# A change to a kernel

A Trainium2 kernel in raw Bass. Each change is traced through the code before it is run; then its result is given, and at the end why.

## The inputs

From the reference program:

~~~python
D_MODEL = 1024
BATCH = 1
SEQ = 2048
DEPTH = 1
DEC_BATCH = 8
DEC_SEQ = 1
PAST_LEN = 8192
PAGE_SIZE = 128
HEAD_DIM = 64
BLOCK = 128
POOL_WINDOWS = (2, 4, 8, 16)
N_POOL_GROUPS = 4
POOL_GROUP = D_MODEL // 16
W_POOL = N_POOL_GROUPS * POOL_GROUP
POOL_BUF = 15
DIL_CONFIGS = ((128, 1), (512, 4), (2048, 16))
DIL_MAX = 2048
N_HEADS_DIL = 6
W_DIL = N_HEADS_DIL * HEAD_DIM
W_CONV = D_MODEL // 4
CONV_WIDTH = 3
CONV_BUF = CONV_WIDTH - 1
N_HEADS_SWA = 4
N_KV_SWA = 2
GQA_GROUP = N_HEADS_SWA // N_KV_SWA
W_SWA = N_HEADS_SWA * HEAD_DIM
W_SWA_KV = N_KV_SWA * HEAD_DIM
SWA_WINDOW = 128
D_MIX = W_POOL + W_DIL + W_CONV + W_SWA
PROJ_SIZES = (W_POOL, W_POOL,
              W_DIL, W_DIL, W_DIL, W_DIL,
              W_CONV, W_CONV, W_CONV, W_CONV,
              W_SWA, W_SWA_KV, W_SWA_KV, W_SWA)
D_PROJ = 2 * W_POOL + 4 * W_DIL + 4 * W_CONV + 2 * W_SWA + 2 * W_SWA_KV
RMS_EPS = 1e-6
kernel_name = "hymba_pool_dilated_conv_swa_step"
def setup_inputs(seed: int = 0) -> dict:
    key = jax.random.key(seed)
    ks = jax.random.split(key, 24)
    f32 = jnp.float32
    wb = min(DIL_MAX, PAST_LEN)
    wd = min(SWA_WINDOW, PAST_LEN)
    nrm = lambda k, shape, s=1.0: jax.random.normal(k, shape, f32) * s
    return {
        "x_prompt": nrm(ks[0], (BATCH, SEQ, D_MODEL)),
        "x_sample": nrm(ks[1], (DEC_BATCH, DEC_SEQ, D_MODEL)),
        "c_prompt": nrm(ks[2], (BATCH, D_MODEL)),
        "c_sample": nrm(ks[3], (DEC_BATCH, D_MODEL)),
        "state_pool": nrm(ks[4], (DEPTH, DEC_BATCH, POOL_BUF, W_POOL)),
        "cache_dil_k": nrm(ks[5], (DEPTH, DEC_BATCH, wb, N_HEADS_DIL, HEAD_DIM)),
        "cache_dil_v": nrm(ks[6], (DEPTH, DEC_BATCH, wb, N_HEADS_DIL, HEAD_DIM)),
        "state_conv": nrm(ks[7], (DEPTH, DEC_BATCH, CONV_BUF, W_CONV)),
        "cache_swa_k": nrm(ks[8], (DEPTH, DEC_BATCH, wd, N_KV_SWA, HEAD_DIM)),
        "cache_swa_v": nrm(ks[9], (DEPTH, DEC_BATCH, wd, N_KV_SWA, HEAD_DIM)),
        "norm_g": 1.0 + nrm(ks[10], (DEPTH, D_MODEL), 0.02),
        "w_ada": nrm(ks[11], (DEPTH, D_MODEL, 3 * D_MODEL), 0.5 * D_MODEL ** -0.5),
        "b_ada": nrm(ks[12], (DEPTH, 3 * D_MODEL), 0.02),
        "w_in": nrm(ks[13], (DEPTH, D_MODEL, D_PROJ), D_MODEL ** -0.5),
        "w_pool": nrm(ks[14], (DEPTH, N_POOL_GROUPS, POOL_GROUP, POOL_GROUP), POOL_GROUP ** -0.5),
        "pool_scale": 1.0 + nrm(ks[15], (DEPTH, W_POOL), 0.1),
        "conv_w": nrm(ks[16], (DEPTH, CONV_WIDTH, W_CONV), CONV_WIDTH ** -0.5),
        "swa_sink": nrm(ks[17], (DEPTH, N_HEADS_SWA), 0.5),
        "w_out": nrm(ks[18], (DEPTH, D_MIX, D_MODEL), D_MIX ** -0.5),
        "final_g": 1.0 + nrm(ks[19], (D_MODEL,), 0.02),
    }
def setup_inputs(seed=0):
    import zlib
    import numpy as np
    out = dict(_drawn_inputs(seed))
    spreads = {}
    factors = {'cache_swa_k': 3.026, 'pool_scale': 6.838, 'swa_sink': 8.0, 'final_g': 2.839}
    for name, (base, spread) in spreads.items():
        noise = np.random.default_rng([zlib.crc32(name.encode()), seed]).standard_normal(out[name].shape)
        drawn = base * np.exp(spread * noise) if base else spread * noise
        out[name] = __import__('jax').numpy.asarray(drawn.astype(out[name].dtype))
    for name, factor in factors.items():
        out[name] = (out[name] * factor).astype(out[name].dtype)
    return out
~~~

## The kernel

This version passes the check below. Parts that the changes do not touch are left out, as marked.

~~~python
import math
from contextlib import ExitStack
import numpy as np
import concourse.bass as bass
from concourse import mybir
from concourse.alu_op_type import AluOpType as ALU
F32 = mybir.dt.float32
F32R = mybir.dt.float32r
ACT = mybir.ActivationFunctionType
AX = mybir.AxisListType
P = 128
D = 1024
KD = D // P
T = 2048
NS = 8
# ... lines 16 to 20 left out
Y = 9
# ... lines 22 to 27 left out
CH = 256
HALO = 16
C_ID, C_OFF, C_SELP, C_SLD, C_SLS, C_INVW, C_RCF, C_DB, C_SB, C_NEW, C_EPS, C_M6, C_S6, C_M4, C_S4, C_END = np.cumsum(
    [0, 128, 256, 128, 6, 4, 2, 32, 18, 4, 8, 1, 6, 8, 4, 8]).tolist()
def constants():
# ... lines 33 to 40 left out
    for t in range(2):
        for half in range(2):
            w = (2, 4, 8, 16)[2 * t + half]
            rows = slice(64 * half, 64 * half + 64)
# ... lines 45 to 49 left out
    for h in range(NHS):
        c[:, C_SB + h] = -np.float32(SLOPE_S[h]) * (128 - p)
# ... lines 52 to 58 left out
def build_program(nc, x_prompt, x_sample, c_t, w_ada, b_ada, norm_g, w_tiles, const, pool_w, pool_scale,
                  conv_w, sink, sink_rows, w_out, final_g, dil_kc, dil_vc, swa_kc, swa_vc, pool_state,
# ... lines 61 to 63 left out
    with ExitStack() as ctx:
# ... lines 65 to 67 left out
        class Plan:
            def __init__(self, at):
                self.at = at
            def put(self, name, shape, dtype=F32):
                size = int(np.prod(shape[1:])) * 4
                t = nc.alloc_sbuf_tensor_at(name, shape, dtype, offset=self.at)
                self.at = (self.at + size + 31) // 32 * 32
                assert self.at <= base + arena_bytes, name
                return t
# ... lines 77 to 81 left out
        gate_dram = scratch("gate_dram", [Y, P, T])
# ... lines 83 to 89 left out
        keep = Plan(base)
        consts = keep.put("consts", [P, C_END])
        mod_gate = keep.put("mod_gate", [NS + 1, D])
# ... lines 93 to 106 left out
        b_gate_at = keep.at
        b_gate = keep.put("b_gate", [NS + 1, D])
        ident = consts[:, C_ID:C_ID + P]
        eps = consts[:, C_EPS:C_EPS + 1]
        h_at = keep.at
        h_bytes = KD * TT * 4
        w_at = h_at + 2 * h_bytes
        slot_at = w_at + 6 * D * 4
        SLOT = TT * 4
        assert slot_at + 5 * SLOT <= base + arena_bytes
        h_hi = Plan(h_at).put("h_hi", [P, KD, TT], F32R)
        h_lo = Plan(h_at + h_bytes).put("h_lo", [P, KD, TT], F32R)
        h_f32 = Plan(h_at + h_bytes).put("h_f32", [P, KD, TT])
        wp = Plan(w_at)
# ... lines 121 to 123 left out
        main = [Plan(slot_at + (1 - b) * SLOT).put(f"main{b}", [P, TT]) for b in range(2)]
        main_hi = [Plan(slot_at + (1 - b) * SLOT).put(f"main_hi{b}", [P, TT], F32R) for b in range(2)]
        main_lo = [Plan(slot_at + (3 - b) * SLOT).put(f"main_lo{b}", [P, TT], F32R) for b in range(2)]
        k_nat = Plan(slot_at + 4 * SLOT).put("k_nat", [P, TT])
        ada_w = Plan(h_at).put("ada_w", [P, 4, KD, 512])
        xp_ = Plan(slot_at)
        x_in = [xp_.put(f"x_in{i}", [P, D]) for i in range(4)]
        junk = Plan(slot_at + 2 * SLOT).put("junk", [P, D])
        b_mod = Plan(slot_at + 3 * SLOT).put("b_mod", [NS + 1, 2 * D])
        mod_sb = Plan(slot_at + 4 * SLOT).put("mod_sb", [NS + 1, 2 * D])
        gate_w = [Plan(slot_at + (2 + b) * SLOT).put(f"gate_w{b}", [P, KD, 256]) for b in range(2)]
        cp = Plan(slot_at + 2 * SLOT)
# ... lines 136 to 144 left out
        assert cp.at <= slot_at + 5 * SLOT
        kv_nat = [Plan(b_gate_at + 2048 * b).put(f"kv_nat{b}", [P, 4, P]) for b in range(2)]
        ap_ = Plan(h_at)
        q_st, kh_st, kl_st = ([[ap_.put(f"{n}0{h}", [P, T], F32R) for h in range(2)]] for n in ("q_st", "kh_st", "kl_st"))
        v_dil = [ap_.put(f"v_dil{c}", [P, 16, P]) for c in range(3)]
        logits_at = ap_.at
# ... lines 151 to 154 left out
        logits_end = ap_.at
        ap_.put("dec_ps_place", [P, 136])
        swa_at = ap_.at
# ... lines 158 to 161 left out
        assert ap_.at <= w_at
# ... lines 163 to 165 left out
        zp = Plan(w_at)
        zn = zp.put("zn", [NS, len(ZN_TILES) * P])
        tail_rows = zp.put("tail_rows", [15, 512])
        assert zp.at <= w_at + 3 * 4096
        op = Plan(swa_at)
        wo_hi = op.put("wo_hi", [P, Y, D], F32R)
        assert op.at <= w_at
        bp = Plan(w_at)
        wo_lo = bp.put("wo_lo", [P, Y, D], F32R)
        raw_at = bp.at
        wo_raw = [bp.put(f"wo_raw{b}", [P, D]) for b in range(2)]
        attention_at = bp.at
        bias_swa = bp.put("bias_swa", [P, 2, 256])
        dec_at = bp.at
        assert slot_at + 2 * SLOT <= attention_at
        bp = Plan(slot_at + 3 * SLOT)
        table_at = bp.at
        bias_dil = bp.put("bias_dil", [P, 3, 2, 256])
        o_st = [bp.put(f"o_st{b}", [P, 4, 132]) for b in range(4)]
        table_end = bp.at
        sink_now = bp.put("sink_now", [P, 2])
        op = Plan(h_at)
        y_hi = [op.put(f"y_hi{b}", [P, Y, P], F32R) for b in range(2)]
        y_lo = [op.put(f"y_lo{b}", [P, Y, P], F32R) for b in range(2)]
        mix_in = [op.put(f"mix_in{b}", [P, 3, 3, 132]) for b in range(2)]
        swa_in = [op.put(f"swa_in{b}", [P, 2, 132]) for b in range(2)]
        x_res = [op.put(f"x_res{b}", [P, D]) for b in range(2)]
        gates = [op.put(f"gates{b}", [P, 5, P]) for b in range(2)]
        o_mix = op.put("o_mix", [P, 640])
        resid = [op.put(f"resid{b}", [P, D]) for b in range(2)]
        gate_all = op.put("gate_all", [P, D])
        y_t = [op.put(f"y_t{b}", [P, Y, P]) for b in range(2)]
        y_out = [op.put(f"y_out{b}", [P, D]) for b in range(2)]
        final_g_sb = op.put("final_g_sb", [P, D])
        junk_o = op.put("junk_o", [P, D])
# ... lines 201 to 203 left out
        ys_hi = op.put("ys_hi", [P, Y, NS], F32R)
        ys_lo = op.put("ys_lo", [P, Y, NS], F32R)
        assert op.at <= swa_at
        psum = ctx.enter_context(nc.psum_tensor("psum", [P, 8, 512], F32))
# ... lines 208 to 234 left out
        lo_stored = [sem(f"lo_stored{b}") for b in range(2)]
# ... lines 236 to 262 left out
        wo_loaded = [sem(f"wo_loaded{b}") for b in range(2)]
        wo_hi_ready = sem("wo_hi_ready")
        wo_split = sem("wo_split")
# ... lines 266 to 294 left out
        dec_s_ready = sem("dec_s_ready")
# ... lines 296 to 303 left out
        dec_pv = sem("dec_pv")
# ... lines 305 to 351 left out
        def attention_qk(eng, kind, p, c0, c1, done):
            qt = 4 + p if kind == 0 else 7 + p
            for h in range(2):
# ... lines 355 to 359 left out
                for part, st in ((0, kh_st), (1, kl_st)):
                    for half in (slice(0, 64), slice(64, 128)):
                        eng.dma_start(st[kind][h][half, c0:c1].bitcast(F32), k[part, :, c0:c1]).then_inc(done, 16)
# ... lines 363 to 401 left out
            def v(self, h, back):
                if self.kind:
                    return v_swa[:, self.i - back, :]
                return v_dil[self.c][:, self.i - back, 64 * h:64 * h + 64]
            def bias(self, h):
                t = bias_swa[:, h, :] if self.kind else bias_dil[:, self.c, h, :]
                return t if self.full else t[:, P:256]
            def cols(self):
                return slice(0, 256) if self.full else slice(self.own, self.own + P)
            def halves(self):
                return ((0, 1), (P, 0)) if self.full else ((self.own, 0),)
        units = [Unit(0, c, i) for c in range(3) for i in range(16)] + [Unit(1, 0, i) for i in range(16)]
        def rounds(eng, body):
# ... lines 415 to 420 stand in the diff
            d = DILATIONS[c]
            rows = cache[b] if isinstance(b, int) else cache[bass.ds(b, 1)].rearrange("a t e -> (a t) e")
            return rows[2048 - P * d:2048, :].rearrange("(p r) e -> r p e", r=d)[0]
        def out_load(eng, j, b):
            rows = bass.ds(P * j, P)
            eng.dma_start(mix_in[b][:], mix_dram[:, rows, :, :].rearrange("c q j w -> q c j w")).then_inc(tile_in[b], 16)
            eng.dma_start(swa_in[b][:], swa_mix_dram[rows, :, :]).then_inc(tile_in[b], 16)
        def gates_load(eng, j, b):
            rows = bass.ds(P * j, P)
            eng.dma_start(gates[b][:], gate_dram[4:Y, :, rows].rearrange("m p t -> p m t")).then_inc(gates_in[b], 16)
            eng.dma_start(y_t[b][:, 0:4, :], yac_dram[:, :, rows].rearrange("m p t -> p m t")).then_inc(gates_in[b], 16)
        def res_load(eng, j, b):
            eng.dma_start(x_res[b][:], x_prompt[bass.ds(P * j, P), :]).then_inc(x_again[b], 16)
# ... lines 434 to 439 left out
        dp = Plan(w_at)
# ... lines 441 to 449 left out
        assert dp.at <= attention_at, (dp.at, attention_at)
        dec_p = bp.put("dec_p", [48, 408])
        dp = Plan(dec_at)
        dec_s = dp.put("dec_s", [P, 3, 48])
        dec_s4 = dp.put("dec_s4", [24, 48])
        dec_ss = dp.put("dec_ss", [P, 32])
        dec_ss4 = dp.put("dec_ss4", [NS, 32])
        dec_red = dp.put("dec_red", [P, 3, 6])
        dec_own = dp.put("dec_own", [24, 6])
        dec_sown = dp.put("dec_sown", [NS, 4])
        dec_pt4 = dp.put("dec_pt4", [24, 48])
        dec_pst4 = dp.put("dec_pst4", [NS, 32])
        sink_col = dp.put("sink_col", [32, 1])
        dec_small = dp.put("dec_small", [P, 16])
# ... lines 464 to 473 stand in the diff
        assert dp.at <= b_gate_at + 4096 and ap_.at + 1536 <= w_at
        dp = Plan(table_at)
        dec_vn = dp.put("dec_vn", [24, 384])
        dec_svn = dp.put("dec_svn", [NS, P])
        dec_m6 = dp.put("dec_m6", [48, 6, 64])
        dec_m4 = dp.put("dec_m4", [96, 4, 64])[64:96]
        dec_state = dp.put("dec_state", [P, 2, NS, 15])
        dec_conv = dp.put("dec_conv", [P, 2, NS, 2])
        dec_g = dp.put("dec_g", [P, Y, NS])
        dec_y = dp.put("dec_y", [P, Y, NS])
        dec_a = dp.put("dec_a", [P, 2, NS])
        dec_b = dp.put("dec_b", [P, 2, NS])
        dec_x = dp.put("dec_x", [NS, D])
        dec_fg = dp.put("dec_fg", [NS, D])
        assert dp.at <= table_end, (dp.at, table_end)
        dec_r = Plan(raw_at).put("dec_r", [NS, D])
        dec_junk = Plan(raw_at + 4096).put("dec_junk", [NS, D])
# ... lines 491 to 495 left out
        def _(sp):
            for dst, src in ((c_sb[:], c_t), (consts[:], const), (g_t[:], norm_g), (b_mod[:], b_ada[:, 0:2 * D]),
                             (b_gate[:], b_ada[:, 2 * D:]), (pool_scale_t[:], pool_scale), (conv_w_t[:], conv_w),
# ... lines 499 to 519 left out
            for q in range(2):
                sp.dma_start(gate_w[q][:], wv[:, :, 2 * D + 256 * q:2 * D + 256 * q + 256]).then_inc(gate_loaded[q], 16)
# ... lines 522 to 535 left out
            def store(t, half, ts, kind):
# ... lines 537 to 547 left out
                else:
                    for h in range(2):
                        r = slice(64 * h, 64 * h + 64)
                        sp.dma_start(qk_dram[t - K0, h, 0], main_hi[b][r, 0:T].bitcast(F32)).then_inc(main_stored[b], 16)
                        sp.dma_start(qk_dram[t - K0, h, 1], main_lo[b][r, 0:T].bitcast(F32)).then_inc(lo_stored[b], 16)
# ... lines 553 to 557 left out
                if ts == 1:
                    for q in range(2):
                        sp.wait_ge(gate_mm, q + 1)
                        sp.dma_start(gate_w[q][:], wv[:, :, 2 * D + 512 + 256 * q:2 * D + 768 + 256 * q]).then_inc(
                            gate_loaded[q], 16)
            walk(sp, store)
            for b in range(2):
                sp.wait_ge(main_stored[b], 16 * (main_stores(NT + b) - 2))
                sp.wait_ge(lo_stored[b], 32 * (3 + b))
# ... lines 567 to 570 left out
            for b in range(2):
                sp.wait_ge(main_stored[b], 16 * main_stores(NT + b))
                sp.wait_ge(lo_stored[b], 32 * (4 + b))
# ... lines 574 to 586 left out
            sp.dma_start(dec_q[:], zrow("dq").partition_broadcast(P)).then_inc(dec_loaded, 16)
            sp.dma_start(dec_sq[:].rearrange("p (s e) -> p s e", s=NS), zrow("sq").partition_broadcast(P)).then_inc(
                dec_loaded, 16)
            for n in range(3):
                sp.dma_start(dec_qn[NS * n:NS * n + NS, :], zrow("dq")).then_inc(dec_loaded, 16)
                sp.dma_start(dec_kn[NS * n:NS * n + NS, :], zrow("dk")).then_inc(dec_loaded, 16)
            sp.dma_start(dec_sk[:].rearrange("p (s g) e -> p s (g e)", s=NS), swa_kc.rearrange("s p e -> p s e")).then_inc(
                dec_loaded, 16)
            sp.dma_start(dec_sqn[:], zrow("sq")).then_inc(dec_loaded, 16)
            for x in range(2):
                sp.dma_start(dec_skn[:, :, x, :], zrow("sk").rearrange("s (g e) -> s g e", g=2)).then_inc(dec_loaded, 16)
            sp.dma_start(sink_col[:], sink_rows).then_inc(dec_loaded, 16)
            load_swa(sp, 0)
# ... lines 600 to 610 stand in the diff
                        sp.wait_ge(dec_pv, 4 * (b - 1) + c + 1)
                    sp.dma_start(dec_v[c][:], cache_rows(dil_vc, b, c)).then_inc(dec_v_loaded[c], 16)
# ... lines 613 to 618 stand in the diff
                sp.wait_ge(mix_stored[b], 16 * (UNITS // 16 + 1))
            for b in range(2):
                out_load(sp, b, b)
                gates_load(sp, b, b)
            for b in range(2):
                res_load(sp, b, b)
            sp.dma_start(final_g_sb[:], final_g).then_inc(fg_loaded, 16)
            for n in range(3):
                sp.dma_start(dec_vn[NS * n:NS * n + NS, :], zrow("dv")).then_inc(dec_tail_loaded, 16)
            sp.dma_start(dec_svn[:], zrow("sv")).then_inc(dec_tail_loaded, 16)
            sp.dma_start(dec_state[:], pool_state).then_inc(dec_tail_loaded, 16)
            sp.dma_start(dec_conv[:], conv_state).then_inc(dec_tail_loaded, 16)
            sp.dma_start(dec_x[:], x_sample).then_inc(dec_tail_loaded, 16)
# ... lines 632 to 665 left out
        def _(pool):
# ... lines 667 to 672 left out
            def load(t, half, ts, kind):
# ... lines 674 to 698 left out
            def mixes(i, us):
                for g in range(len(us) // 4):
# ... lines 701 to 712 left out
                    pool.sem_inc(store_open, 1)
                    pool.dma_start(dst, o_st[g % 4][:]).then_inc(mix_stored[g % 4], 16)
                    if len(us) == len(units) and g in ROW_GROUPS:
# ... lines 716 to 718 left out
                        if x >= 2:
                            pool.wait_ge(dec_link, ROW_LINKS * (NS // 2 * i + x - 2) + 1)
                            pool.sem_inc(store_open, 1)
# ... lines 722 to 727 left out
            def residual(j, half, b, first):
                pool.wait_ge(x_again[b], 16 * (half + 1))
                pool.wait_ge(res_gated, j + 1)
                nc.gpsimd.tensor_tensor(resid[b][:], resid[b][:], x_res[b][:], ALU.add).then_inc(res_ready, 1)
            out_walk(pool, residual)
        @block.tensor
        def _(pe):
# ... lines 735 to 839 left out
            for m in range(2):
                pe.transpose(psum[0:15, 5, P * m:P * m + P], tail_u[:, m, :], ident)
                last = pe.transpose(psum[0:2, 5, 256 + P * m:256 + P * m + P], tail_z[:, m, :], ident)
            last.then_inc(tail_t, 1)
# ... lines 844 to 882 left out
                for h in range(2):
                    hs = u.halves()
                    for x, (c, back) in enumerate(hs):
                        k = 2 * h + x
                        m = pe.matmul(psum[64 * h:64 * h + 64, OT_BANK + g % 2, P * (n % 4):P * (n % 4) + P],
                                      u.v(h, back), probs_t[n % 2][:, k, :], start=(x == 0), stop=(x == len(hs) - 1))
                m.then_inc(pv_done, 1)
            def turn_out(gbase, g):
                pe.wait_ge(ot_copied, gbase + g + 1)
                if g:
                    pe.wait_ge(o_copied, gbase + g)
                for x in range(4):
                    m = pe.transpose(psum[:, ON_BANK, P * x:P * x + P], o_t[:, x, :], ident)
# ... lines 896 to 924 stand in the diff
                        pe.wait_ge(dec_v_loaded[c], 16 * (b + 1))
                        pe.matmul(psum[0:48, DEC_BANK, 0:384], dec_pz[:, c, 48 * b:48 * b + 48], dec_v[c][:],
                                  start=(b == 0 and c == 0), stop=False).then_inc(dec_pv, 1)
                    pe.wait_ge(dec_sv_loaded[b % 2], 16 * (b // 2 + 1))
                    pe.matmul(psum[64:96, DEC_BANK, 384:512], dec_psz[:, 32 * b:32 * b + 32], dec_sv[b % 2][:],
                              start=(b == 0), stop=False).then_inc(dec_pv, 1)
            def attend(i, us):
                base, gbase, n = 64 * i, 16 * i, len(us)
                for s in range(n + OUT_LAG + 1 - 4):
                    if len(us) < len(units):
                        decode(s)
                    if s < n:
                        scores(base, s, us[s], i)
# ... lines 938 to 945 left out
            for n in range(2):
                m = pe.matmul(bank(n), consts[0:NS + 1, C_SELP:C_SELP + P], mod_gate[:, 512 * n:512 * n + 512],
# ... lines 948 to 954 left out
            def out_half(b, n):
                for k in range(Y):
                    c = slice(512 * n, 512 * n + 512)
                    m = three(bank(2 * b + n), y_hi[b][:, k, :], y_lo[b][:, k, :], wo_hi[:, k, c], wo_lo[:, k, c],
                              k == 0, k == Y - 1)
# ... lines 960 to 969 left out
            pe.wait_ge(wo_split, Y)
# ... lines 971 to 981 left out
            for m in range(5):
                src, sel = ((dec_m6, consts[0:48, C_S6:C_S6 + NS]) if m < 3 else (dec_m4, consts[64:96, C_S4:C_S4 + NS]))
# ... lines 984 to 992 left out
            for n in range(2):
                for k in range(Y):
                    c = slice(512 * n, 512 * n + 512)
                    m = three(psum[0:NS, 6 + n, :], ys_hi[:, k, :], ys_lo[:, k, :], wo_hi[:, k, c], wo_lo[:, k, c], k == 0, k == Y - 1)
# ... lines 997 to 999 left out
        def _(act):
            act.wait_ge(const_loaded, 16 * 9)
            nc.scalar.activation(c_silu[:], c_sb[:], ACT.Silu).then_inc(c_ready, 1)
            def x_round(j, first):
                for i in range(4):
# ... lines 1005 to 1009 left out
                    nc.scalar.activation(small[:, 8 + i:9 + i], small[:, i:i + 1], ACT.Sqrt, scale=1.0 / D, bias=eps).then_inc(
# ... lines 1011 to 1023 left out
            nc.scalar.activation(small[0:NS, 8:9], small[0:NS, 0:1], ACT.Sqrt, scale=1.0 / D, bias=eps[0:NS]).then_inc(
# ... lines 1025 to 1028 left out
            def split_w(t, half, ts):
                b = ts % 2
                act.wait_ge(w_loaded[b], 16 * (half + 1))
# ... lines 1032 to 1046 left out
            def evac(t, half, ts, kind):
                b = ts % 2
                if ts + 1 < NT:
                    split_w(t + 1, half + ts % 2, ts + 1)
# ... lines 1051 to 1056 left out
                elif ts >= 2:
                    act.wait_ge(main_stored[b], 16 * half)
                for g, (c0, c1) in enumerate(GROUPS):
                    n = min(c1, T) - c0
                    act.wait_ge(group_done, 5 * t + g + 1)
                    if kind == "gate":
                        m = nc.scalar.activation(main[b][:, c0:c0 + n], bank(g, n), ACT.Silu)
                        m.then_inc(act_evac if g == 4 else bank_free[g], 1)
                    else:
                        nc.scalar.activation(main_hi[b][:, c0:c0 + n], bank(g, n), ACT.Copy,
                                             scale=-0.125 if kind == "q" else 1.0).then_inc(act_evac, 1)
            walk(act, evac)
            def weights(k):
# ... lines 1070 to 1080 stand in the diff
                                         accum_out=dec_small[0:32, 5:6]).then_inc(dec_exp, 1)
            def attend(i, us):
                base, gbase, n = 64 * i, 16 * i, len(us)
# ... lines 1084 to 1093 stand in the diff
                        if s >= 4:
                            act.wait_ge(pt_done, base + s - 3)
                        for h in range(2):
                            st = stats[s // 4 % 4]
                            m = nc.scalar.activation(probs[s % 4][:, h, u.cols()], xs_[s % 2][:, h, u.cols()], ACT.Exp,
                                                     scale=-1.0, bias=st[:, s % 4, 2 * h:2 * h + 1],
                                                     accum_out=st[:, s % 4, 2 * h + 1:2 * h + 2])
                        m.then_inc(p_ready, 1)
                    if s >= OUT_LAG - 1 and (s - OUT_LAG + 1) % 4 == 0 and (s - OUT_LAG + 1) // 4 < n // 4:
                        copy_ot(base, gbase, (s - OUT_LAG + 1) // 4)
                    if s >= OUT_LAG + 1 and (s - OUT_LAG - 1) % 4 == 0:
                        copy_o(i, gbase, (s - OUT_LAG - 1) // 4)
            def copy_ot(base, gbase, g):
# ... lines 1107 to 1125 left out
            def out_c(j, b):
# ... lines 1127 to 1129 left out
                nc.scalar.activation(fin[:, 4 + b:5 + b], fin[:, b:b + 1], ACT.Sqrt, scale=1.0 / D, bias=eps).then_inc(
# ... lines 1131 to 1153 left out
            nc.scalar.activation(dec_small[0:NS, 10:11], dec_small[0:NS, 8:9], ACT.Sqrt, scale=1.0 / D,
# ... lines 1155 to 1157 left out
        def _(dve):
# ... lines 1159 to 1179 left out
            def mod_add(j):
                dve.wait_ge(mod_mm, j + 1)
                dve.tensor_tensor(mod_sb[:, bass.ds(512 * j, 512)], psum[0:NS + 1, 4, :],
                                  b_mod[:, bass.ds(512 * j, 512)], ALU.add).then_inc(mod_added, 1)
# ... lines 1184 to 1194 left out
            link(dve.scalar_tensor_tensor(mod_scale[:], mod_ps[:, KD:2 * KD, :], 1.0,
                                          g_t[:].unsqueeze(2).broadcast_to([P, KD, NS + 1]), ALU.add, ALU.mult))
# ... lines 1197 to 1200 left out
            dve.tensor_tensor(dve_s, dve_s, mod_shift[:, :, 0:NS], ALU.add).then_inc(h_aff, 1)
# ... lines 1202 to 1206 left out
            for k in range(KD):
                dve.wait_ge(h_hi_ready, k + 1)
                dve.tensor_scalar(h_f32[:, k, 0:T], h_f32[:, k, 0:T], mod_scale[:, k, NS:NS + 1],
                                  mod_shift[:, k, NS:NS + 1], ALU.mult, ALU.add).then_inc(h_aff, 1)
# ... lines 1211 to 1213 left out
            def chunk(n):
# ... lines 1215 to 1218 left out
                W = HALO + CH
                link(dve.tensor_tensor(sum_a[:, :, 1:W], u_in[:, :, 1:W], u_in[:, :, 0:W - 1], ALU.add))
                link(dve.tensor_tensor(sum_b[:, :, 3:W], sum_a[:, :, 3:W], sum_a[:, :, 1:W - 2], ALU.add))
                link(dve.tensor_tensor(sum_a[:, 1, 7:W], sum_b[:, 1, 7:W], sum_b[:, 1, 3:W - 4], ALU.add))
                link(dve.tensor_tensor(sum_b[:, 1, 15:W], sum_a[:, 1, 15:W], sum_a[:, 1, 7:W - 8], ALU.add))
                for m in range(2):
                    for half, s in ((0, sum_a), (1, sum_b)):
                        r = slice(64 * half, 64 * half + 64)
                        last = dve.scalar_tensor_tensor(diff[r, m, :], s[r, m, HALO:W], 1.0 / (2, 4, 8, 16)[2 * m + half],
                                                        u_in[r, m, HALO:W], ALU.mult, ALU.subtract)
                if n == 0:
                    link(last)
                    for half, s in ((0, sum_a), (1, sum_b)):
                        r = slice(64 * half, 64 * half + 64)
                        rc = consts[r, C_RCF:C_RCF + 32].rearrange("p (m t) -> p m t", m=2)
                        link(dve.tensor_tensor(s[r, :, 0:16], s[r, :, HALO:HALO + 16], rc, ALU.mult))
                        last = dve.tensor_tensor(diff[r, :, 0:16], s[r, :, 0:16], u_in[r, :, HALO:HALO + 16], ALU.subtract)
                last.then_inc(diff_ready, 1)
                link(dve.tensor_tensor(ch_in[:], ch_in[:], cc_in[:], ALU.mult))
                for m in range(2):
                    for j in range(3):
# ... lines 1240 to 1244 left out
                        else:
                            ins = dve.scalar_tensor_tensor(acc, z, wj, acc, ALU.mult, ALU.add)
# ... lines 1247 to 1255 left out
                for m in range(2):
                    last = dve.scalar_tensor_tensor(yac[:, m, :], psum[:, 5, CH * m:CH * m + CH], pool_scale_t[:, m:m + 1],
                                                    gate_in[:, m, :], ALU.mult, ALU.mult)
                last.then_inc(yac_ready, 1)
            def evac(t, half, ts, kind):
# ... lines 1261 to 1265 left out
                elif kind == "plain" and ts >= 2:
                    dve.wait_ge(main_stored[b], 16 * half)
                if ts == K0:
                    dve.wait_ge(yac_stored, 16 * NCH)
                if ts >= K0 + 2:
                    dve.wait_ge(lo_stored[b], 32 * ((ts - K0) // 2))
                if K0 < ts < Q0:
                    dve.wait_ge(kv_t, turns(ts - 1)[-1][0] + 1)
                for g, (c0, c1) in enumerate(GROUPS):
                    n = min(c1, T) - c0
                    if kind == "plain":
                        dve.wait_ge(group_done, 5 * t + g + 1)
                        last = dve.tensor_copy(main[b][:, c0:c0 + n], bank(g, n))
# ... lines 1279 to 1282 left out
                    else:
                        dve.wait_ge(act_evac, V0 - GATE0 + 5 * (ts - K0) + g + 1)
                        last = dve.scalar_tensor_tensor(main_lo[b][:, c0:c0 + n], bank(g, n),
                                                        -0.125 if kind == "q" else 1.0,
                                                        main_hi[b][:, c0:c0 + n].bitcast(F32), ALU.mult, ALU.subtract)
                        if kind == "k":
                            last = dve.tensor_copy(k_nat[:, c0:c0 + n], bank(g, n))
# ... lines 1290 to 1292 left out
                    else:
                        last.then_inc(bank_free[g], 1)
                if 0 <= ts - CHUNK0 < NCH:
                    chunk(ts - CHUNK0)
                if ts == 1:
                    for q in range(4):
                        dve.wait_ge(gate_mm, q + 1)
                        dve.tensor_tensor(mod_gate[:, 256 * q:256 * q + 256], psum[0:NS + 1, 5, 0:256],
                                          b_gate[:, 256 * q:256 * q + 256], ALU.add).then_inc(gate_added, 1)
# ... lines 1302 to 1308 left out
            dve.tensor_copy(tail_rows[0:2, 256:512], psum[0:2, 5, 256:512]).then_inc(zs_copied, 1)
            dve.wait_ge(zs_copied, 6)
            dve.tensor_tensor(zc_s[:], zn[:, 256:512], zn[:, 512:768], ALU.mult).then_inc(zc_ready, 1)
            dve.wait_ge(lo_stored[0], 32 * 4)
            dve.wait_ge(kv_t, len(TURNS))
            dve.tensor_scalar(neg_sink[:], neg_sink[:], -1.0, None, ALU.mult).then_inc(sink_negated, 1)
            dve.wait_ge(sink_negated, 1)
            heads = lambda ap, n: ap.rearrange("p (s h) -> p s h", h=n)
            def window_logits(half):
                prod = dec_prod[:, 0:1024]
                part = slice(16 * half, 16 * half + 16)
                link(dve.tensor_tensor(prod.rearrange("p (y x e) -> p y x e", x=2, e=64),
                                       dec_sq[:, 1024 * half:1024 * half + 1024].rearrange("p (y x e) -> p y x e", x=2, e=64),
# ... lines 1322 to 1329 stand in the diff
                                                  dec_skn[:].rearrange("s g x e -> s (g x e)"), NS, NHS)):
                    pr = dec_prod[0:rows, 0:64 * n]
                    link(dve.tensor_tensor(pr, q, k, ALU.mult))
                    link(dve.tensor_reduce(own[:], pr.rearrange("p (x e) -> p x e", e=64), AX.X, ALU.add))
                    last = dve.scalar_tensor_tensor(
                        heads(full[:], n), own[:].unsqueeze(1).broadcast_to([rows, NS, n]), 0.125,
                        consts[0:rows, C_NEW:C_NEW + NS].unsqueeze(2).broadcast_to([rows, NS, n]), ALU.mult, ALU.add)
                last.then_inc(dec_s_ready, 1)
            def row_logits(i, x):
                n = NS // 2 * i + x
                dve.wait_ge(dec_loaded, 16 * DEC_LOADS)
                dve.wait_ge(dec_k_loaded[x % 2], 48 * (2 * i + x // 2 + 1))
                prod = dec_prod[:].rearrange("p (c e) -> p c e", c=3)
                dve.tensor_tensor(prod, dec_k[x % 2][:], dec_q[:, bass.ds(n, 1), :].broadcast_to([P, 3, 384]),
                                  ALU.mult).then_inc(dec_link, 1)
                dve.wait_ge(dec_link, ROW_LINKS * n + 1)
                dve.tensor_reduce(dec_red[:], prod.rearrange("p c (h e) -> p c h e", e=64), AX.X, ALU.add).then_inc(
                    dec_link, 1)
                dve.wait_ge(dec_link, ROW_LINKS * n + 2)
                dve.scalar_tensor_tensor(dec_s[:, :, bass.ds(6 * n, 6)], dec_red[:], 0.125,
                                         consts[:, C_DB:C_DB + 18].rearrange("p (c h) -> p c h", c=3),
                                         ALU.mult, ALU.add).then_inc(dec_link, 1)
# ... lines 1352 to 1393 stand in the diff
            def pair_tables(i, kind):
                off = consts[:, C_OFF:C_OFF + 256]
                for h in range(2):
                    if kind and h == 0:
                        dve.wait_ge(lo_stored[1], 32 * 5)
                    if kind == 0:
                        slope = consts[:, bass.ds(C_SLD + 2 * i + h, 1)]
                        for c, d in enumerate(DILATIONS):
                            last = dve.tensor_scalar(bias_dil[:, c, h, :], off, slope, float(d), ALU.mult, ALU.mult)
                    else:
                        slope = consts[:, bass.ds(C_SLS + 2 * i + h, 1)]
                        last = dve.tensor_scalar(bias_swa[:, h, :], off, slope, None, ALU.mult)
                if kind:
                    last = dve.tensor_copy(sink_now[:], neg_sink[:, bass.ds(2 * i, 2)])
                last.then_inc(bias_ready, 1)
# ... lines 1409 to 1422 stand in the diff
                    if s >= COPY_LAG:
                        m = s - COPY_LAG
                        u = us[m]
                        dve.wait_ge(pt_done, base + m + 1)
                        if m >= 2:
                            dve.wait_ge(pv_done, base + m - 1)
                        src = bank(PT_BANK + m % 2).rearrange("p (k q) -> p k q", q=P)
                        dst = probs_t[m % 2]
                        if u.full:
                            dve.tensor_copy(dst[:], src).then_inc(pt_copied, 1)
                        else:
                            dve.tensor_copy(dst[:, 0:4:2, :], src[:, 0:4:2, :]).then_inc(pt_copied, 1)
                    if s < n:
# ... lines 1436 to 1442 left out
                        dve.sem_inc(unit_open, 1)
                        for h in range(2):
                            c = u.cols()
                            m = dve.tensor_tensor_reduce(
                                out=xs_[s % 2][:, h, c], in0=psum[:, S_BANK + s % 2, 256 * h + c.start:256 * h + c.stop],
                                in1=u.bias(h), scale=1.0, scalar=sink_now[:, h:h + 1] if u.kind else 3.0e38,
                                op0=ALU.add, op1=ALU.min,
# ... lines 1450 to 1455 left out
            def combine(j, half, b, first):
# ... lines 1457 to 1461 left out
                dve.wait_ge(tile_in[b], 32 * (half + 1))
# ... lines 1463 to 1473 left out
                for c in range(3):
                    last = dve.tensor_tensor(v6(30 + 6 * c), v6(6 * c), st[:, c, :, :, 1], ALU.mult)
                olink(last)
                olink(dve.tensor_tensor(v6(48), v6(30), v6(36), ALU.add))
                dve.tensor_tensor(v6(48), v6(48), v6(42), ALU.add)
                olink(dve.tensor_tensor(v4(54), v4(18), ss[:, :, :, 1], ALU.add))
                olink(dve.reciprocal(fac[:, 48:58], fac[:, 48:58]))
                olink(dve.tensor_tensor(fac[:, 0:18].rearrange("p (c x) -> p c x", c=3),
                                        fac[:, 0:18].rearrange("p (c x) -> p c x", c=3),
                                        fac[:, 48:54].unsqueeze(1).broadcast_to([P, 3, 6]), ALU.mult))
# ... lines 1484 to 1486 left out
                f = lambda a: fac[:, a:a + 6].rearrange("p (j h) -> p j h", h=2).unsqueeze(3).broadcast_to([P, 3, 2, 64])
# ... lines 1488 to 1490 left out
                dve.tensor_tensor(o_mix[:, 384:640].rearrange("p (j h e) -> p j h e", h=2, e=64),
                                  swa_in[b][:, :, 0:P].rearrange("p j (h e) -> p j h e", e=64),
                                  fac[:, 54:58].rearrange("p (j h) -> p j h", h=2).unsqueeze(3).broadcast_to([P, 2, 2, 64]),
                                  ALU.mult)
                olink(dve.tensor_tensor(op_, src(1), f(6), ALU.mult))
                olink(dve.tensor_tensor(o_mix[:, 0:384], o_mix[:, 0:384], o_part[:], ALU.add))
                olink(dve.tensor_tensor(op_, src(2), f(12), ALU.mult))
                dve.tensor_tensor(o_mix[:, 0:384], o_mix[:, 0:384], o_part[:], ALU.add).then_inc(mixed, 1)
                assert n[0] == LINKS, n[0]
            def gate_mix(j, half, b):
                dve.wait_ge(gates_in[b], 32 * (half + 1))
# ... lines 1502 to 1511 left out
            def final_norm(j, half, b, first):
# ... lines 1513 to 1515 left out
                if not first:
                    dve.wait_ge(y_stored[b], 16 * half)
                dve.scalar_tensor_tensor(y_out[b][:], resid[b][:], fin[:, 2 + b:3 + b], final_g_sb[:], ALU.mult, ALU.mult).then_inc(
                    y_ready, 1)
            def decode_branches():
                dve.wait_ge(dec_tail_loaded, 16 * DEC_TAIL_LOADS)
                u_new = zs_t[:, 0:2, :]
                for m in range(2):
                    for half in range(2):
                        w = (2, 4, 8, 16)[2 * m + half]
                        r = slice(64 * half, 64 * half + 64)
                        last = dve.tensor_reduce(dec_a[r, m, :], dec_state[r, m, :, 16 - w:15], AX.X, ALU.add)
                link(last)
                link(dve.tensor_tensor(dec_a[:], dec_a[:], u_new, ALU.add))
                for m in range(2):
                    last = dve.scalar_tensor_tensor(dec_a[:, m, :], dec_a[:, m, :], consts[:, C_INVW + m:C_INVW + m + 1],
                                                    u_new[:, m, :], ALU.mult, ALU.subtract)
                last.then_inc(dec_diff, 1)
                link(dve.tensor_tensor(dec_b[:], zs_t[:, 2:4, :], zs_t[:, 4:6, :], ALU.mult))
                for m in range(2):
                    link(dve.tensor_scalar(dec_b[:, m, :], dec_b[:, m, :], conv_w_t[:, m, 2:3], None, ALU.mult))
                    for j in (1, 0):
                        link(dve.scalar_tensor_tensor(dec_b[:, m, :], dec_conv[:, m, :, j], conv_w_t[:, m, j:j + 1],
                                                      dec_b[:, m, :], ALU.mult, ALU.add))
# ... lines 1540 to 1542 left out
            def decode_own():
                dve.wait_ge(dec_o_done, 1)
                dve.tensor_tensor(dec_m6[:], psum[0:48, DEC_BANK, 0:384].rearrange("p (h e) -> p h e", e=64),
                                  consts[0:48, C_M6:C_M6 + 6].unsqueeze(2).broadcast_to([48, 6, 64]), ALU.mult)
                dve.tensor_tensor(
                    dec_m4.rearrange("p (g x) e -> p g x e", x=2),
                    psum[64:96, DEC_BANK, 384:512].rearrange("p (g e) -> p g e", e=64).unsqueeze(2).broadcast_to([32, 2, 2, 64]),
                    consts[64:96, C_M4:C_M4 + 4].rearrange("p (g x) -> p g x", x=2).unsqueeze(3).broadcast_to([32, 2, 2, 64]),
# ... lines 1551 to 1588 left out
            for n in range(2):
                c = slice(512 * n, 512 * n + 512)
                last = dve.tensor_tensor(dec_r[:, c], psum[0:NS, 6 + n, :], mod_gate[0:NS, c], ALU.mult)
            link(last)
            dve.tensor_tensor(dec_r[:], dec_r[:], dec_x[:], ALU.add).then_inc(dec_res, 1)
# ... lines 1594 to 1604 left out
def kernel(**inputs):
# ... lines 1606 to 1610 left out
    starts, at = {}, 0
    for n, w in Z_PARTS:
        starts[n] = at
        at += w
# ... lines 1615 to 1622 left out
    w_out = x["w_out"][0]
    w_out = _np.concatenate([w_out[0:256], w_out[640:896], w_out[256:640], w_out[896:1152]], axis=0)
    arrays = {
# ... lines 1626 to 1629 left out
        "b_ada": _np.broadcast_to(x["b_ada"], (NS + 1, 3 * D)),
# ... lines 1631 to 1636 left out
        "sink": _np.broadcast_to(x["swa_sink"], (P, NHS)),
        "sink_rows": _np.tile(x["swa_sink"][0], NS)[:, None],
        "w_out": w_out.reshape(Y, P, D).transpose(1, 0, 2),
        "final_g": _np.broadcast_to(x["final_g"], (P, D)),
# ... lines 1641 to 1649 left out
    outs = [("y_prompt", (T, D)), ("y_sample", (NS, D)), ("pool_p", (15, 256)), ("pool_s", (NS, 15, 256)),
# ... lines 1651 to 1669 left out
~~~

## The check

Each version is built for the chip and then run in the instruction-level simulator with its race detector on. The run must end, and the outputs must be finite and agree with the reference within bounds. A version can fail by a data race, a semaphore race, a deadlock, NaN or inf, wrong values, a read of memory that it has not written, or a refusal by the build. The simulator fills memory that was never written with NaN and refuses most reads of bytes that still belong to an earlier tile.

## Change 1, to the kernel above

~~~diff
--- before.py
+++ after.py
@@ -415,6 +415,7 @@
             with eng.Fori(0, 2) as i:
                 body(i, units)
             body(2, units[:48])
+        W_STEP = 32
         TURN_LAG, COPY_LAG, PV_LAG, OUT_LAG = 3, 4, 5, 10
         S_BANK, PT_BANK, OT_BANK, ON_BANK, DEC_BANK = 0, 2, 4, 6, 7
         def cache_rows(cache, b, c):
@@ -464,10 +465,10 @@
         stats = [dp.put(f"stats{b}", [P, 4, 4]) for b in range(4)]
         assert dp.at <= table_at and bp.at <= base + arena_bytes
         dec_ps = Plan(logits_end).put("dec_ps", [32, 136])
-        dp = Plan(raw_at)
+        dp = Plan(raw_at - 2 * 4 * D)
         dec_pz = dp.put("dec_pz", [P, 3, NS * 54])
         dec_psz = dp.put("dec_psz", [P, NS * 36])
-        assert dp.at <= attention_at
+        assert dp.at <= raw_at
         dp = Plan(b_gate_at)
         dec_v = [dp.put(f"dec_v{c}", [P, 384]) for c in range(2)] + [Plan(ap_.at).put("dec_v2", [P, 384])]
         dec_sv = [dp.put(f"dec_sv{b}", [P, P]) for b in range(2)]
@@ -600,11 +601,11 @@
             for load, p, used in ((load_dil, 1, 48), (load_swa, 1, 64), (load_dil, 2, 64 + 48)):
                 sp.wait_ge(pv_done, used)
                 load(sp, p)
+            def weights_load(k):
+                sp.dma_start(wo_raw[k % 2][:], w_out[:, k, :]).then_inc(wo_loaded[k % 2], 16)
             sp.wait_ge(dec_s_ready, 2)
-            for k in range(Y):
-                if k >= 2:
-                    sp.wait_ge(wo_split, k - 1)
-                sp.dma_start(wo_raw[k % 2][:], w_out[:, k, :]).then_inc(wo_loaded[k % 2], 16)
+            for k in range(2):
+                weights_load(k)
             for b in range(NS):
                 for c in range(3):
                     if b:
@@ -613,6 +614,9 @@
                 if b >= 2:
                     sp.wait_ge(dec_pv, 4 * (b - 1))
                 sp.dma_start(dec_sv[b % 2][:], swa_vc[b]).then_inc(dec_sv_loaded[b % 2], 16)
+            for k in range(2, Y):
+                sp.wait_ge(wo_split, k - 1)
+                weights_load(k)
             sp.wait_ge(pv_done, UNITS)
             sp.wait_ge(o_turned, UNITS // 4)
             for b in range(4):
@@ -896,29 +900,30 @@
                 m.then_inc(o_turned, 1)
             def decode(s):
                 if s == 4:
-                    pe.wait_ge(dec_s_ready, 2)
+                    pe.wait_ge(dec_s_ready, 1)
                     for c in range(3):
                         pe.transpose(psum[0:48, DEC_BANK, P * c:P * c + P], dec_s[:, c, :], ident)
                     pe.transpose(psum[0:48, DEC_BANK, 384:408], dec_s4[:], ident[0:24, 0:24]).then_inc(dec_st, 1)
-                if s == 12:
+                if s == 9:
                     pe.wait_ge(dec_exp, 1)
+                    pe.wait_ge(dec_s_ready, 2)
                     pe.transpose(psum[0:32, DEC_BANK, 0:P], dec_ss[:], ident)
                     pe.transpose(psum[0:32, DEC_BANK, P:136], dec_ss4[:], ident[0:NS, 0:NS]).then_inc(dec_st, 1)
-                if s == 22:
+                if s == 14:
                     pe.wait_ge(dec_pn, 1)
                     pe.wait_ge(dec_exp, 2)
                     for c in range(3):
                         pe.transpose(psum[:, DEC_BANK, 48 * c:48 * c + 48], dec_p[:, P * c:P * c + P], ident[0:48, 0:48])
                     pe.transpose(psum[0:24, DEC_BANK, 144:192], dec_p[:, 384:408], ident[0:48, 0:48]).then_inc(
                         dec_pt_done, 1)
-                if s == 30:
+                if s == 17:
                     pe.wait_ge(dec_pt_ready, 1)
                     pe.wait_ge(dec_pn, 2)
                     pe.transpose(psum[:, DEC_BANK, 0:32], dec_ps[:, 0:P], ident[0:32, 0:32])
                     pe.transpose(psum[0:NS, DEC_BANK, 32:64], dec_ps[:, P:136], ident[0:32, 0:32]).then_inc(
                         dec_pt_done, 1)
-                if 36 <= s < 36 + 2 * NS and s % 2 == 0:
-                    b = (s - 36) // 2
+                if 20 <= s < 20 + 2 * NS and s % 2 == 0:
+                    b = (s - 20) // 2
                     if b == 0:
                         pe.wait_ge(dec_pt_ready, 2)
                     for c in range(3):
@@ -1070,11 +1075,11 @@
                 act.wait_ge(wo_loaded[k % 2], 16 * (k // 2 + 1))
                 nc.scalar.copy(wo_hi[:, k, :], wo_raw[k % 2][:]).then_inc(wo_hi_ready, 1)
             def decode(s):
-                if s == 10:
+                if s == 7:
                     act.wait_ge(dec_neg, 1)
                     nc.scalar.activation(dec_p[:], psum[0:48, DEC_BANK, 0:408], ACT.Exp, bias=dec_small[0:48, 0:1],
                                          accum_out=dec_small[0:48, 1:2]).then_inc(dec_exp, 1)
-                if s == 18:
+                if s == 12:
                     act.wait_ge(dec_neg, 2)
                     nc.scalar.activation(dec_small[0:32, 6:7], sink_col[:], ACT.Exp, bias=dec_small[0:32, 4:5])
                     nc.scalar.activation(dec_ps[:], psum[0:32, DEC_BANK, 0:136], ACT.Exp, bias=dec_small[0:32, 4:5],
@@ -1084,10 +1089,10 @@
                 for s in range(n + OUT_LAG + 2 - 4):
                     if len(us) < len(units):
                         decode(s)
-                        if s == 2:
+                        if s == W_STEP:
                             act.wait_ge(pv_done, 128)
-                        if s % 2 == 0 and 8 <= s <= 2 * Y + 6:
-                            weights(s // 2 - 4)
+                        if s >= W_STEP and (s - W_STEP) % 2 == 0 and (s - W_STEP) // 2 < Y:
+                            weights((s - W_STEP) // 2)
                     if s < n:
                         u = us[s]
                         act.wait_ge(x_ready, base + s + 1)
@@ -1322,8 +1327,10 @@
                                        dec_sk[:, 8 * half:8 * half + 8, :].unsqueeze(2).broadcast_to([P, 8, 2, 64]), ALU.mult))
                 link(dve.tensor_reduce(dec_ss[:, part], prod.rearrange("p (x e) -> p x e", e=64), AX.X, ALU.add))
                 v = heads(dec_ss[:, part], 4)
-                dve.scalar_tensor_tensor(v, v, 0.125, consts[:, C_SB:C_SB + 4].unsqueeze(1).broadcast_to([P, NS // 2, 4]),
-                                         ALU.mult, ALU.add)
+                last = dve.scalar_tensor_tensor(v, v, 0.125, consts[:, C_SB:C_SB + 4].unsqueeze(1).broadcast_to(
+                    [P, NS // 2, 4]), ALU.mult, ALU.add)
+                if half:
+                    last.then_inc(dec_s_ready, 1)
             def new_logits():
                 for own, full, q, k, rows, n in ((dec_own, dec_s4, dec_qn[:], dec_kn[:], 24, NHD),
                                                  (dec_sown, dec_ss4, dec_sqn[:],
@@ -1352,42 +1359,38 @@
             def decode(s):
                 if s == 0:
                     dve.wait_ge(dec_link, ROW_LINKS * NS)
-                    dve.sem_inc(dec_s_ready, 1)
-                    dve.wait_ge(lo_stored[1], 32 * 5)
-                if s < 2:
-                    window_logits(s)
-                if s == 2:
                     new_logits()
-                if s == 8:
+                if s in (2, 5):
+                    window_logits(s // 5)
+                if s == 6:
                     dve.wait_ge(dec_st, 1)
                     dve.tensor_reduce(dec_small[0:48, 0:1], psum[0:48, DEC_BANK, 0:408], AX.X, ALU.max,
                                       negate=True).then_inc(dec_neg, 1)
-                if s == 13:
+                if s == 8:
                     dve.wait_ge(dec_exp, 1)
                     link(dve.reciprocal(dec_small[0:48, 2:3], dec_small[0:48, 1:2]))
                     dve.tensor_scalar(dec_p[:], dec_p[:], dec_small[0:48, 2:3], None, ALU.mult).then_inc(dec_pn, 1)
-                if s == 16:
+                if s == 11:
                     dve.wait_ge(dec_st, 2)
                     link(dve.tensor_reduce(dec_small[0:32, 4:5], psum[0:32, DEC_BANK, 0:136], AX.X, ALU.max, negate=True))
                     link(dve.tensor_scalar(dec_small[0:32, 7:8], sink_col[:], -1.0, None, ALU.mult))
                     dve.tensor_tensor(dec_small[0:32, 4:5], dec_small[0:32, 4:5], dec_small[0:32, 7:8], ALU.min).then_inc(
                         dec_neg, 1)
-                if s == 21:
+                if s == 14:
                     dve.wait_ge(dec_exp, 2)
                     link(dve.tensor_tensor(dec_small[0:32, 5:6], dec_small[0:32, 5:6], dec_small[0:32, 6:7], ALU.add))
                     link(dve.reciprocal(dec_small[0:32, 5:6], dec_small[0:32, 5:6]))
                     dve.tensor_scalar(dec_ps[:], dec_ps[:], dec_small[0:32, 5:6], None, ALU.mult).then_inc(dec_pn, 1)
-                if s == 27:
-                    dve.wait_ge(wo_split, Y)
+                if s == 13:
                     dve.memset(dec_psz[:], 0.0)
                     link(dve.memset(dec_pz[:], 0.0))
                 own = lambda ap, n: ap.rearrange("p (s x) -> p s x", s=NS)[:, :, 0:n]
-                if s == 28:
+                if s == 15:
                     dve.wait_ge(dec_pt_done, 1)
                     for c in range(3):
                         dve.tensor_copy(own(dec_pz[:, c, :], 6), heads(psum[:, DEC_BANK, 48 * c:48 * c + 48], 6))
                     dve.tensor_copy(dec_pt4[:], psum[0:24, DEC_BANK, 144:192]).then_inc(dec_pt_ready, 1)
-                if s == 32:
+                if s == 18:
                     dve.wait_ge(dec_pt_done, 2)
                     dve.tensor_copy(own(dec_psz[:], 4), heads(psum[:, DEC_BANK, 0:32], 4))
                     dve.tensor_copy(dec_pst4[:], psum[0:NS, DEC_BANK, 32:64]).then_inc(dec_pt_ready, 1)
@@ -1409,14 +1412,16 @@
                 dve.wait_ge(bias_ready, 2 * i + kind + 1)
             def weights(k):
                 dve.wait_ge(wo_hi_ready, k + 1)
+                if k == Y - 2:
+                    dve.wait_ge(dec_pv, 4 * NS)
                 dve.tensor_tensor(wo_lo[:, k, :], wo_raw[k % 2][:], wo_hi[:, k, :].bitcast(F32), ALU.subtract).then_inc(
                     wo_split, 1)
             def attend(i, us):
                 base, gbase, n = 64 * i, 16 * i, len(us)
                 for s in range(n + COPY_LAG):
                     if len(us) < len(units):
-                        if s % 2 == 0 and 10 <= s <= 2 * Y + 8:
-                            weights(s // 2 - 5)
+                        if s > W_STEP and (s - W_STEP) % 2 == 1 and (s - W_STEP) // 2 < Y:
+                            weights((s - W_STEP) // 2)
                         decode(s)
                     elif s in ROW_STEPS:
                         row_logits(i, ROW_STEPS.index(s))
~~~

### Trace

1. Hunks in order.
 - `W_STEP = 32` is a new constant.
 - `dec_pz` and `dec_psz` move from `raw_at` to `raw_at - 2 * 4 * D`, with a new assert.
 - SP: `wo_raw` loads 0 and 1 stay ahead of the `dec_v`/`dec_sv` loop. Loads 2 to 8 go behind it, waiting on `wo_split`.
 - PE `decode`: steps 4, 12, 22, 30, 36+ become 4, 9, 14, 17, 20+. `dec_s_ready` is waited at 1, then at 2. All use bank 7.
 - ACT: the exps move to 7 and 12. `weights` and the wait on `pv_done` 128 move to step 32 on.
 - DVE `window_logits`: the second half increments `dec_s_ready`.
 - DVE `decode`: `new_logits` is at 0, the windows at 2 and 5, the rest earlier. The waits on `lo_stored[1]` and `wo_split` go, and so does the `sem_inc`.
 - DVE `weights`: from step 33, with a wait on `dec_pv` at k = 7.

2. Space. `wo_lo` is 9 rows of 4096 bytes at `w_at`, ending at `raw_at` = `w_at` + 36864. The new base is `w_at` + 28672, the start of row 7. `dec_pz` takes 3*432*4 = 5184 bytes and `dec_psz` 288*4 = 1152, together 6336 of the 8192. The assert holds, and only rows 7 and 8 alias them.

3. Can `wo_lo` overwrite `dec_pz` before PE has read it? Each b makes three `dec_v` matmuls and one `dec_sv` matmul, each with `then_inc(dec_pv, 1)`, so 8 trips give 32. `weights(7)` waits `dec_pv, 4 * NS` = 32 before its write, and `weights(8)` follows it on DVE. Rows 0 to 6 do not touch the alias. `dec_pt4` and `dec_pst4` live elsewhere, so nothing unseen is needed from the alias after 32.

4. Does the memset at DVE step 13 hit live data? Row 7 and 8 bytes lie in the earlier `Plan(w_at)` decode area (its exact layout is left out). Its printed consumers are DVE: `row_logits`, `new_logits` at 0 and `window_logits` at 2 and 5. Their products and reductions are passed to `link`, so the last read of the inputs and of `dec_prod` is before 13. Input DMAs were waited through `dec_loaded` and `dec_k_loaded`. The two memsets end in a `link`, and the copies at 15 and 18 fill only the own columns, so the zeros are in place first.

5. `dec_s_ready`. `new_logits` gives 1 at step 0, and `window_logits(1)` gives 2 at step 5. PE at 4 waits 1 and reads `dec_s`, whose last write DVE awaited by `dec_link, ROW_LINKS * NS`, and `dec_s4`. PE at 9 waits 2 and reads `dec_ss` and `dec_ss4`. Half 0 has no increment of its own; it is older on the same DVE queue, which the Trainium skill's PSUM page calls strict FIFO. Besides, half 1's product and reduction are awaited after it by `link`, and the skill's Vector page says one intervening DVE op removes the stale read. Only DVE increments this semaphore, so no wait can be met by another engine.

6. Does SP overwrite `wo_raw`'s old bytes early? It waits 2, now reached after `window_logits(1)`, the last user of the old decode inputs. Order is kept.

7. The removed wait on `lo_stored[1]` 160: who now protects slot 2? SP waits `lo_stored[b], 32 * (4 + b)`, which is 160 for b = 1, before it issues the `dec_loaded` group. DVE waited that whole group in `row_logits` before step 0 of the last round. The removed wait repeated this order.

8. Bank 7 chain:
 - PE 4 → `dec_st` 1 → DVE 6 reads → `dec_neg` 1 → ACT 7 reads → `dec_exp` 1 → PE 9 writes.
 - `dec_st` 2 → DVE 11 → `dec_neg` 2 → ACT 12 → `dec_exp` 2 → PE 14 writes.
 - `dec_pt_done` 1 → DVE 15 copies → `dec_pt_ready` 1 → PE 17 writes.
 - `dec_pt_done` 2 → DVE 18 → `dec_pt_ready` 2 → PE 20.
 Every new write of the bank waits for the last reader. `dec_p` is normalised at DVE 8 after `dec_exp` 1 and read at PE 14 after `dec_pn` 1. `dec_ps` is normalised at 14 and read at PE 17 after `dec_pn` 2. The open accumulations use partitions 0:48 and 64:96, which are different quadrants, so their start flags do not clear each other.

9. Can the lags make a cycle? The lags are TURN 3, COPY 4, PV 5, OUT 10. PE reaching step s needs DVE near s-2 and, through the output turn, ACT at most about s-2. DVE reaching s needs PE s-1 scores and ACT about s-3. ACT reaching s needs DVE s-1 and PE s-1. The tightest pairs are:
 - DVE 8 on ACT 7, which needs DVE 6;
 - ACT 7 on DVE 6 and ACT 12 on DVE 11;
 - DVE 15 on PE 14, which needs ACT 12;
 - PE 17 on DVE 15;
 - DVE 18 on PE 17.
 Each waits on an earlier step number, and the producer does not need the waiter's step. No cycle. The turn and output call sites on PE are partly left out; the margin rests on the printed lags.

10. Weight pipeline. ACT does `weights(k)` at 32+2k, from 32 to 48, inside range(56). DVE has s = 33+2k, from 33 to 49, inside range(52). s = 51 gives k = 9, which is excluded. SP load k waits `wo_split` k-1, meaning weight k-2 is finished with that slot; load 2 waits 1, load 8 waits 7. `wo_loaded` thresholds stay 16*(k//2+1). DVE subtracts only after `wo_hi_ready`, so ACT's read of the slot is done too.

11. Is there a cycle through SP? Its `dec_v` loop waits only on `dec_pv`: b = 7, c = 2 waits 4*6+3 = 27, posted by PE at step 32. Weight loads are no longer needed by that loop. Load 2 then feeds ACT at 36, and PE 32 does not need ACT 36. DVE 47 waits for `dec_pv` 32 from PE 34, whose loads precede `weights_load(2)` on SP. It drains.

12. Are `dec_v` loads too early now? `dec_v[0..1]` and `dec_sv` fill the old `b_gate`/`kv_nat` bytes, whose work ended before attention. SP also passed `pv_done` 112 and `dec_s_ready` 2. `dec_v2` sits at `ap_.at`, above all swa storage, so the missing wait on swa units does not matter. Each reuse keeps its `dec_pv` threshold.

13. ACT's later wait on `pv_done` 128: `wo_hi` sits on swa bytes, and the wait is emitted at step 32 immediately before `weights(0)`. The exps at 7 and 12 write `dec_p`, `dec_ps` and `dec_small`, outside that area. The final PE `wo_split, Y` wait remains.

14. Weighing. No printed access is left unordered, no count falls short and nothing reads an unwritten byte. The riskiest new access is the `wo_lo` rows 7 and 8 write over `dec_pz`/`dec_psz`; `if k == Y - 2: dve.wait_ge(dec_pv, 4 * NS)` closes it. The remaining doubt is the omitted layout lines and PE step order. The forecast is a pass.

Verdict before the run: it passes the check (chance of passing: 88 in 100).

### Result

The version passed the check.

## Why change 1 passed

A near version deadlocked:

~~~text
DeadlockException: Deadlock detected!
simulate(): machine quiescent with 7 timeline(s) still parked — deadlock:
  Core 0: ACT waits for SP, SP waits for PE, PE waits for ACT.
  The program has branches, so an instruction said to be still to come may never run.
  Core 0: ACT is stuck at I-7913 (TensorCopy, kernel.py:1073): wo_loaded0 (Sem176) is 0 and must be >= 16. SP I-758 (DMACopy, kernel.py:616) would add 16, but comes 4 instructions after I-750, where SP is stuck; 4 more instructions would add to it.
[cut]
~~~

From that version to this one:

~~~diff
--- before.py
+++ after.py
@@ -416,5 +416,5 @@
                 body(i, units)
             body(2, units[:48])
-        W_STEP = 28
+        W_STEP = 32
         TURN_LAG, COPY_LAG, PV_LAG, OUT_LAG = 3, 4, 5, 10
         S_BANK, PT_BANK, OT_BANK, ON_BANK, DEC_BANK = 0, 2, 4, 6, 7
@@ -602,4 +602,9 @@
                 sp.wait_ge(pv_done, used)
                 load(sp, p)
+            def weights_load(k):
+                sp.dma_start(wo_raw[k % 2][:], w_out[:, k, :]).then_inc(wo_loaded[k % 2], 16)
+            sp.wait_ge(dec_s_ready, 2)
+            for k in range(2):
+                weights_load(k)
             for b in range(NS):
                 for c in range(3):
@@ -610,9 +615,7 @@
                     sp.wait_ge(dec_pv, 4 * (b - 1))
                 sp.dma_start(dec_sv[b % 2][:], swa_vc[b]).then_inc(dec_sv_loaded[b % 2], 16)
-            sp.wait_ge(dec_s_ready, 2)
-            for k in range(Y):
-                if k >= 2:
-                    sp.wait_ge(wo_split, k - 1)
-                sp.dma_start(wo_raw[k % 2][:], w_out[:, k, :]).then_inc(wo_loaded[k % 2], 16)
+            for k in range(2, Y):
+                sp.wait_ge(wo_split, k - 1)
+                weights_load(k)
             sp.wait_ge(pv_done, UNITS)
             sp.wait_ge(o_turned, UNITS // 4)
@@ -1418,6 +1421,6 @@
                 for s in range(n + COPY_LAG):
                     if len(us) < len(units):
-                        if s >= W_STEP + 2 and (s - W_STEP) % 2 == 0 and (s - W_STEP) // 2 <= Y:
-                            weights((s - W_STEP) // 2 - 1)
+                        if s > W_STEP and (s - W_STEP) % 2 == 1 and (s - W_STEP) // 2 < Y:
+                            weights((s - W_STEP) // 2)
                         decode(s)
                     elif s in ROW_STEPS:
~~~

The riskiest place is the loop through the weight pipeline. ACT takes `weights(0)` at step `W_STEP`, and SP must be able to issue its load without ACT going past that step.

In the near version, every `wo_raw` load stood behind the `dec_v` loop. That loop needs `dec_pv` 25 to 27 for b = 7, and PE posts these for b = 6 at step 20 + 12 = 32. With `W_STEP = 28`, ACT stopped before the exp of unit 28. With `TURN_LAG` 3, PE likely needs that exp at step 31, so it never reached step 32 and `dec_pv` stayed at 24.

The message fits: `wo_loaded0` is 0 and must be 16, and ACT, SP and PE form a ring. I-750 is likely the b = 7, c = 0 load waiting for 25: three DMAs follow it before I-758, the first weight load, which is 4 instructions on.

The passing version issues loads 0 and 1 in `for k in range(2):` ahead of the loop. ACT first needs load 2 at step 36. By then PE can run step 32, since that needs about unit 28. Moving `W_STEP` to 32 adds slack, and the diff also puts each DVE `weights(k)` one step behind ACT's instead of two; whether moving the loads or moving `W_STEP` alone would suffice is not run. The rule comes from the code and the message: an in-order queue must not hold a load behind a wait that is met only after its consumer has gone past the step where it needs that load.

The trace in hindsight. The forecast was right. Step 11 decided it: it counted 4*6+3 = 27, placed that increment at PE step 32, and set it against ACT's need for load 2 at 36. Step 10's ranges 56 and 52, and its last steps 48 and 49, recount correctly. Step 2's 6336 of 8192 bytes, and step 3's 32 increments, also agree. No step's conclusion is false, but step 4 is loose in one place: `row_logits` does not pass its instructions to `link`; it increments `dec_link` and waits on it directly, which orders them just as well. Step 9 rests on left-out PE call sites, step 4 on a left-out layout, and step 12 on left-out `ap_` lines. The pass settles those doubts for the simulator only. In step 5, the skill page's remark on an intervening op concerns a Vector reader, so it does not by itself prove PE's read of half 0 on a chip.

To carry over. When loads move behind another loop on the same in-order queue, find the wait in that loop whose value is posted latest and the step at which its producer posts it, then check that the consumer of the moved load does not have to pass first.
